# A change to a kernel

A Trainium2 kernel in Tile for eight cores. Each change is traced through the code before it is run; then its result is given, and at the end why.

## The inputs

From the reference program:

~~~python
D_MODEL = 1024
BATCH = 1
SEQ = 256
DEPTH = 2
GRID_W = 64
CTX_LEN = 256
MIX_WIDTH = D_MODEL
FNET_WIDTH = MIX_WIDTH // 2
FNET_GROUPS = 4
FNET_GROUP_DIM = FNET_WIDTH // FNET_GROUPS
GLA_WIDTH = MIX_WIDTH - FNET_WIDTH
GLA_HEADS = 4
GLA_DV = GLA_WIDTH // GLA_HEADS
GLA_DK = GLA_DV // 2
GLA_QK = GLA_HEADS * GLA_DK
GATE_RANK = 16
GATE_NORMALIZER = 16.0
GLA_CHUNK = 64
D_FF = 2816
N_EXPERTS = 8
TOP_K = 2
EXPERT_FF = 3584
N_DENSE = (DEPTH + 1) // 2
N_MOE = DEPTH // 2
EPS = 1e-6
SPLIT_POINTS = (FNET_WIDTH,
                FNET_WIDTH + GLA_QK,
                FNET_WIDTH + 2 * GLA_QK,
                FNET_WIDTH + 2 * GLA_QK + GLA_WIDTH,
                FNET_WIDTH + 2 * GLA_QK + 2 * GLA_WIDTH,
                FNET_WIDTH + 2 * GLA_QK + 2 * GLA_WIDTH + GATE_RANK)
IN_WIDTH = FNET_WIDTH + 2 * GLA_QK + 2 * GLA_WIDTH + 2 * GATE_RANK
kernel_name = 'hybrid_fnet_gla_moe_dit'
_drawn_inputs = setup_float32
def setup_float32(seed: int = 0) -> dict:
    key = jax.random.key(0)
    ks = jax.random.split(key, 26)
    nrm = lambda k, shape, s: jax.random.normal(k, shape, jnp.float32) * s
    D = D_MODEL
    return {
        'x': nrm(ks[0], (BATCH, SEQ, D), 1.0),
        'c': nrm(ks[1], (BATCH, D), 1.0),
        'ctx': nrm(ks[2], (BATCH, CTX_LEN, D), 1.0),
        'c_ctx': nrm(ks[3], (D,), 1.0),
        'w_mod': nrm(ks[4], (DEPTH, D, 6 * D), 0.5 * D ** -0.5),
        'b_mod': nrm(ks[5], (DEPTH, 6 * D), 0.02),
        'norm_mix_w': 1.0 + nrm(ks[6], (DEPTH, D), 0.02),
        'norm_ffn_w': 1.0 + nrm(ks[7], (DEPTH, D), 0.02),
        'w_in': nrm(ks[8], (DEPTH, D, IN_WIDTH), D ** -0.5),
        'w_gate_f': nrm(ks[9], (DEPTH, GATE_RANK, GLA_QK), GATE_RANK ** -0.5),
        'b_gate_f': nrm(ks[10], (DEPTH, GLA_QK), 0.5),
        'w_gate_b': nrm(ks[11], (DEPTH, GATE_RANK, GLA_QK), GATE_RANK ** -0.5),
        'b_gate_b': nrm(ks[12], (DEPTH, GLA_QK), 0.5),
        'gla_norm_w': 1.0 + nrm(ks[13], (DEPTH, GLA_DV), 0.02),
        'w_out': nrm(ks[14], (DEPTH, MIX_WIDTH, D), MIX_WIDTH ** -0.5),
        'ffn_w1': nrm(ks[15], (N_DENSE, D, D_FF), D ** -0.5),
        'ffn_w3': nrm(ks[16], (N_DENSE, D, D_FF), D ** -0.5),
        'ffn_w2': nrm(ks[17], (N_DENSE, D_FF, D), D_FF ** -0.5),
        'router_w': nrm(ks[18], (N_MOE, D, N_EXPERTS), D ** -0.5),
        'moe_w1': nrm(ks[19], (N_MOE, N_EXPERTS, D, EXPERT_FF), D ** -0.5),
        'moe_w3': nrm(ks[20], (N_MOE, N_EXPERTS, D, EXPERT_FF), D ** -0.5),
        'moe_w2': nrm(ks[21], (N_MOE, N_EXPERTS, EXPERT_FF, D), EXPERT_FF ** -0.5),
        'final_norm_w': 1.0 + nrm(ks[22], (D,), 0.02),
    }
def setup_float32(seed=0):
    import zlib
    import numpy as np
    out = dict(_drawn_inputs(seed))
    spreads = {}
    factors = {'norm_mix_w': 4.62, 'norm_ffn_w': 3.311, 'gla_norm_w': 8.0, 'final_norm_w': 2.83}
    for name, (base, spread) in spreads.items():
        noise = np.random.default_rng([zlib.crc32(name.encode()), seed]).standard_normal(out[name].shape)
        drawn = base * np.exp(spread * noise) if base else spread * noise
        out[name] = __import__('jax').numpy.asarray(drawn.astype(out[name].dtype))
    for name, factor in factors.items():
        out[name] = (out[name] * factor).astype(out[name].dtype)
    return out
def setup_inputs():
    return {k: jnp.asarray(v).astype(jnp.bfloat16) for k, v in setup_float32(0).items()}
~~~

## The kernel

This version passes the check below. Parts that the changes do not touch are left out, as marked.

~~~python
import numpy as np
from concourse import mybir, bass
import ml_dtypes
BF = mybir.dt.bfloat16
F32 = mybir.dt.float32
I32 = mybir.dt.int32
U16 = mybir.dt.uint16
AL = mybir.AluOpType
AF = mybir.ActivationFunctionType
AX = mybir.AxisListType
EPS = 1e-6
GROUPS = [list(range(8))]
DBG = None
def input_shard_spec():
    A = ("core_a", "core_b", "hbm")
    return {
        "x": (None, A, None),
        "ctx": (None, A, None),
        "c": (None, A),
        "c_ctx": (A,),
        "w_mod": (None, A, None),
        "ffn_w1": (None, None, A),
# ... lines 23 to 31 left out
    ident = np.eye(128)
# ... lines 33 to 56 left out
def kernel(tc, ins, outs):
# ... lines 58 to 62 left out
    def dump(name, ap):
        if DBG is None:
            return
        d = nc.dram_tensor("dbg_" + name, list(ap.shape), ap.dtype)
        nc.gpsimd.dma_start(out=d[tuple(slice(None) for _ in ap.shape)], in_=ap)
        DBG.append("dbg_" + name)
    P = tc.sbuf_pool(name="persist", bufs=1)
    pp = P.__enter__()
    PS = tc.psum_pool(name="ps", bufs=8)
    psp = PS.__enter__()
    MS = tc.manual_schedule()
    MS.__enter__()
    def psum(shape=(128, 512), dt=F32):
        return psp.tile(list(shape), dt, name="ps", tag="ps")
    V, S, T, G, SY = nc.vector, nc.scalar, nc.tensor, nc.gpsimd, nc.sync
    LNEXP = "natural_log_exp_and_others"
    SILU = "silu_and_others"
    W = tc.sbuf_pool(name="moew", bufs=1)
    wp = W.__enter__()
    E = tc.sbuf_pool(name="early", bufs=1)
    ep = E.__enter__()
    cst1 = pp.tile([128, 384], BF, name="cst1")
    cst2 = pp.tile([128, 2048], BF, name="cst2")
    core = pp.tile([128, 16], F32, name="core")
    cc = pp.tile([128, 2], BF, name="cc")
    xt = ep.tile([64, 1024], BF, name="xt", tag="sl")
    rows_a = ep.tile([96, 128], BF, name="rows_a")
    rows_n = ep.tile([16, 128], BF, name="rows_n")
    rows_b = ep.tile([28, 128], BF, name="rows_b")
    epst = pp.tile([128, 1], F32, name="epst")
    wmA = ep.tile([128, 2048], BF, name="wmA", tag="wmA")
    wg2 = pp.tile([32, 2, 128], BF, name="wg2")
    sil = pp.tile([128, 2], BF, name="sil")
    wz = pp.tile([128, 512], BF, name="wz")
    V.memset(wz[:], 0.0)
    def warm(n, cols=512):
        if n:
            t = psum()
            for _ in range(n):
                T.matmul(t[:, 0:cols], lhsT=wz[:, 0:128], rhs=wz[:, 0:cols], start=True, stop=True)
    rcvA = pp.tile([128, 8, 32], F32, name="mr_a")
    cmA = tc.collective(replica_groups=GROUPS, shared_outs=[rcvA[:]], sems=1)
    colA = cmA.__enter__()
    S.preload_act_table_set(SILU)
    S.dma_start(out=cc[:, 0:1], in_=ins["c"][0:1, :].rearrange("o p -> p o"))
    S.dma_start(out=cc[:, 1:2], in_=ins["c_ctx"][:].rearrange("(p o) -> p o", o=1))
    S.dma_start(out=rows_a[:], in_=ins["b_mod"][:, :].rearrange("l (j p) -> (l j) p", p=128))
    S.dma_start(out=rows_n[:], in_=ins["norm_mix_w"][:, :].rearrange("l (j p) -> (l j) p", p=128))
# ... lines 111 to 123 left out
    gh = gpid % 4
    G.memset(epst[:], EPS)
    def late_smalls():
        G.dma_start(out=wg2[0:16, :, 0:64], in_=ins["w_gate_f"][:, :, bass.ds(gh * 64, 64)].rearrange("l r c -> r l c"))
        G.dma_start(out=wg2[16:32, :, 64:128], in_=ins["w_gate_b"][:, :, bass.ds(gh * 64, 64)].rearrange("l r c -> r l c"))
        G.dma_start(out=rows_b[26:28, 0:64], in_=ins["b_gate_f"][:, bass.ds(gh * 64, 64)])
        G.dma_start(out=rows_b[26:28, 64:128], in_=ins["b_gate_b"][:, bass.ds(gh * 64, 64)])
        G.dma_start(out=core[:], in_=core_d[bass.ds(gpid, 1), :, :].rearrange("o p f -> (o p) f"))
        G.dma_start(out=rows_b[24:26, :], in_=ins["gla_norm_w"][:, :])
        G.dma_start(out=rows_b[0:16, :], in_=ins["norm_ffn_w"][:, :].rearrange("l (j p) -> (l j) p", p=128))
        G.dma_start(out=rows_b[16:24, :], in_=ins["final_norm_w"][:].rearrange("(j p) -> j p", p=128))
    V.memset(wg2[:], 0.0)
    ident = cst1[:, 0:128]
    ones_d = cst1[:, 128:256]
# ... lines 138 to 147 left out
    def bload(out, in_, depth=3):
# ... lines 149 to 158 left out
        for o_, i_ in cut:
            inst = SY.dma_start(out=o_, in_=i_)
            bulk.append(inst)
            if len(bulk) > depth:
                tc.add_manual_dep(
                    inst.ins, bulk[-1 - depth].ins.name,
                    mybir.DependencyInfo(mybir.DependencyClass.Sync, mybir.DependencyReason.DATA), reason="dma window")
    def load_win(l):
        w = {}
        wl = ins["w_in"][l, :, :].rearrange("(k p) c -> p k c", p=128)
        w["l"] = pp.tile([128, 8, 32], BF, name="w_l")
        w["k"] = pp.tile([128, 8, 2, 64], BF, name="w_k")
        w["q"] = pp.tile([128, 8, 2, 64], BF, name="w_q")
        w["vu"] = pp.tile([128, 8, 256], BF, name="w_vu")
        w["g"] = pp.tile([128, 8, 128], BF, name="w_g")
# ... lines 174 to 180 left out
    def dup_win(w):
        for nm in "kq":
            G.tensor_copy(w[nm][:, :, 1, :], w[nm][:, :, 0, :])
    def load_wout(l):
        wo = pp.tile([128, 2, 1024], BF, name="w_out")
        bload(wo[:, 0, :], ins["w_out"][l, bass.ds(hh * 128, 128), :])
        bload(wo[:, 1, :], ins["w_out"][l, bass.ds(hh * 128 + 512, 128), :])
        return wo
    win0 = load_win(0)
    bload(cst2[:], second_d[:, :])
    wmB = ep.tile([128, 4096], BF, name="wmB", tag="wmB")
    for q in range(2):
        bload(wmB[:, q * 2048:(q + 1) * 2048], ins["w_mod"][0, :, 2048 + q * 2048:4096 + q * 2048])
    wo0 = load_wout(0)
    wmC = ep.tile([128, 2048], BF, name="wmC", tag="wmA")
    wmD = wp.tile([128, 4096], BF, name="wmD", tag="moe_w1_4")
# ... lines 197 to 199 left out
    f1 = ep.tile([128, 8, 352], BF, name="f1")
    f3 = ep.tile([128, 8, 352], BF, name="f3")
    f2 = ep.tile([128, 3, 1024], BF, name="f2")
    for t_, nm in ((f1, "ffn_w1"), (f3, "ffn_w3")):
        src = ins[nm][0, :, :].rearrange("(k p) c -> p k c", p=128)
        for q in range(2):
            bload(t_[:, 4 * q:4 * q + 4, :], src[:, 4 * q:4 * q + 4, :])
    bload(f2[:, 0:2, :], ins["ffn_w2"][0, 0:256, :].rearrange("(k p) c -> p k c", p=128))
    bload(f2[0:96, 2, :], ins["ffn_w2"][0, 256:352, :])
    NCH = 7
    mw1, mw3, mw2 = [], [], []
    def load_moe(j, pool):
        for nm, lst in (("moe_w1", mw1), ("moe_w3", mw3)):
            t = pool.tile([128, 8, 512], BF, name=f"{nm}_{j}")
            src = ins[nm][0, 0, :, j * 512:(j + 1) * 512].rearrange("(k p) c -> p k c", p=128)
            for q in range(2):
                bload(t[:, 4 * q:4 * q + 4, :], src[:, 4 * q:4 * q + 4, :])
            lst.append(t)
    for j in range(3):
        load_moe(j, wp)
    bmT = pp.tile([128, 96], F32, name="bmT")
    nwT = pp.tile([128, 28], F32, name="nwT")
    rw = pp.tile([128, 8, 8], BF, name="rw")
    rw32 = pp.tile([128, 8, 8], F32, name="rw32")
    res = [pp.tile([128, 8, 32], F32, name=f"res{i}") for i in range(2)]
    modA = pp.tile([128, 16, 2], F32, name="modA")
    modB = pp.tile([128, 32, 2], F32, name="modB")
    modC = pp.tile([128, 48, 2], F32, name="modC")
    def exchange(dst, src, **kw):
        with tc.collective(replica_groups=GROUPS, shared_outs=[dst], sems=1) as c_:
            (recv,) = c_.sems
            c_.remote_dma_broadcast_einops(dst, src, remote_sem=recv, **kw)
            c_.wait_inc(recv, 16, acquire=[dst])
    def mod_mm(nj, pieces):
        pm = psum()
        j0 = 0
        for wt, a, b in pieces:
            for j in range(a, b):
                T.matmul(pm[:, 2 * j0:2 * j0 + 2], lhsT=wt[:, j * 128:(j + 1) * 128], rhs=sil[:], start=True, stop=True)
                j0 += 1
        return pm
    def mod_send(nj, pieces, nm, opened=None, pm=None):
        pm = pm if pm is not None else mod_mm(nj, pieces)
        snd = pp.tile([128, 2 * nj], F32, name="ms_" + nm)
        V.tensor_copy(snd[:], pm[:, 0:2 * nj])
        if opened is not None:
            cm, c_, rcv = opened
            c_.remote_dma_broadcast_einops(rcv[:], snd[:], remote_sem=c_.sems[0], repeat="R p f -> S p R f")
            c_.wait_inc(c_.sems[0], 16, acquire=[rcv[:]])
            cm.__exit__(None, None, None)
            return rcv
        rcv = ep.tile([128, 8, 2 * nj], F32, name="mr_" + nm)
        exchange(rcv[:], snd[:], repeat="R p f -> S p R f")
        return rcv
    def mod_recv(rcv, nj, bias, out):
        V.tensor_reduce(out[:].rearrange("p j v -> p (j v)"), rcv[:].rearrange("p r c -> p c r"), AX.X, AL.add)
        V.tensor_tensor(out[:], out[:], bias.unsqueeze(2).to_broadcast([128, nj, 2]), AL.add)
    pt = psum((128, 1024), BF)
    warm(6)
    mod_send(16, [(wmA, 0, 16)], "a", opened=(cmA, colA, rcvA))
    G.tensor_copy(win0["k"][:, :, 1, :], win0["k"][:, :, 0, :])
    late_smalls()
    G.tensor_copy(win0["q"][:, :, 1, :], win0["q"][:, :, 0, :])
    for dt in range(8):
        T.transpose(pt[:, dt * 64:(dt + 1) * 64], xt[:, dt * 128:(dt + 1) * 128], ident[0:64, 0:64])
    ptv = pt[:, 0:512].rearrange("p (d s t) -> p s d t", d=8, s=2)
    for i in range(2):
        V.tensor_copy(res[i][:], ptv[:, i])
    pt2 = psum((128, 1024), BF)
    T.transpose(pt2[:, 0:96], rows_a[:], ident[0:96, 0:96])
    T.transpose(pt2[:, 96:112], rows_n[:], ident[0:16, 0:16])
    nmT = pp.tile([128, 16], F32, name="nmT")
    V.tensor_copy(bmT[:], pt2[:, 0:96])
    V.tensor_copy(nmT[:], pt2[:, 96:112])
    nmix = [nmT[:, 8 * l:8 * l + 8] for l in range(2)]
    nffn = [nwT[:, 8 * l:8 + 8 * l] for l in range(2)]
    nfin = nwT[:, 16:24]
    glaw = [nwT[:, 24 + l:25 + l] for l in range(2)]
    bgate = [nwT[:, 26 + l:27 + l] for l in range(2)]
    bg40 = pp.tile([128, 2], F32, name="bg40")
    def late_rows():
        pt3 = psum((128, 1024), BF)
        T.transpose(pt3[:, 0:28], rows_b[:], ident[0:28, 0:28])
        V.tensor_copy(nwT[:], pt3[:, 0:28])
        V.tensor_scalar(bg40[:], nwT[:, 26:28], 40.0, None, AL.add)
    def gvec(a, b):
        if b <= 32:
            return modB[:, a:b, :].rearrange("p d v -> p v d")
        return modC[:, a - 32:b - 32, :].rearrange("p d v -> p v d")
    def make_ab(scv, shv, w, nm):
        A = pp.tile([128, 2, 8], F32, name="A_" + nm)
        V.scalar_tensor_tensor(A[:], scv, 1.0, w.unsqueeze(1).to_broadcast([128, 2, 8]), AL.add, AL.mult)
        B = pp.tile([128, 2, 8], F32, name="B_" + nm)
        V.tensor_copy(B[:], shv)
        return A, B
    sq = [pp.tile([128, 8, 32], BF, name=f"sq{i}") for i in range(2)]
    xa = [pp.tile([128, 8, 32], F32, name=f"xa{i}") for i in range(2)]
    rs = pp.tile([128, 2, 32], F32, name="rs")
    def bc(v, i):
        return v[:, i, :].unsqueeze(2).to_broadcast([128, 8, 32])
    def norm_stats(ids, g=None, pr=None):
        for i in ids:
            if pr is not None:
                V.tensor_tensor(xa[i][:], pr[i], bc(g, i), AL.mult)
                V.tensor_tensor(res[i][:], res[i][:], xa[i][:], AL.add)
            S.activation(sq[i][:], res[i][:], AF.Square)
        ps = psum()
        for i in ids:
            for dt in range(8):
                T.matmul(ps[:, 32 * i:32 * i + 32], lhsT=ones_d, rhs=sq[i][:, dt, :], start=dt == 0, stop=dt == 7)
        return ps
    def norm_rs(ids, ps):
        a, n = ids[0], len(ids)
        rsf = rs[:, a:a + n].rearrange("p s t -> p (s t)")
        S.activation(rsf, ps[:, 32 * a:32 * (a + n)], AF.Ln, bias=epst[:])
        S.activation(rsf, rsf, AF.Exp, scale=-0.5)
    def norm_out(ids, A, B, outs_):
        for i in ids:
            V.tensor_tensor(xa[i][:], res[i][:], bc(A, i), AL.mult)
        for i in ids:
            r = rs[:, i].unsqueeze(1).to_broadcast([128, 8, 32])
            if B is None:
                V.tensor_tensor(outs_[i], xa[i][:], r, AL.mult)
            else:
                V.tensor_tensor(xa[i][:], xa[i][:], r, AL.mult)
                V.tensor_tensor(outs_[i], xa[i][:], bc(B, i), AL.add)
    smf = pp.tile([128, 2, 128], BF, name="smf")
    smb = pp.tile([128, 2, 128], BF, name="smb")
    onesr = pp.tile([128, 258], F32, name="onesr")
    Gt = pp.tile([128, 258], F32, name="Gt")
    Q = pp.tile([128, 5], F32, name="Q")
# ... lines 331 to 334 left out
    G.memset(Q[:], 0.0)
    def more_smalls():
        G.dma_start(out=rw[:], in_=ins["router_w"][0, :, :].rearrange("(k p) e -> p k e", p=128))
    def mixing(l, hs, win, wo, tp, pre=None, mid=None, post=None):
        hm = pp.tile([128, 8, 8, 32], BF, name="hm", tag="r1")
        exchange(hm[:].rearrange("p r d t -> p r (d t)"), hs[:].rearrange("p s j d t -> p (s j) (d t)"),
                 rearrange="R p S f -> S p R f")
        hm2 = tp.tile([128, 8, 256], BF, name="hm2")
        V.tensor_copy(hm2[:].rearrange("p d (r t) -> p d r t", t=32), hm[:].rearrange("p r d t -> p d r t"))
        p_l = psum()
        for dt in range(8):
            T.matmul(p_l[0:32, 0:256], lhsT=win["l"][:, dt, :], rhs=hm[:, :, dt, :], start=dt == 0, stop=dt == 7)
        lf = tp.tile([32, 256], BF, name="lf")
        S.copy(lf[:], p_l[0:32, 0:256])
        p_k = psum()
        for dt in range(8):
            T.matmul(p_k[:, 0:256], lhsT=win["k"][:, dt].rearrange("p j c -> p (j c)"), rhs=hm[:, :, dt, :], start=dt == 0, stop=dt == 7)
        p_z = psum()
        T.matmul(p_z[:, 0:256], lhsT=wg2[:, l, :], rhs=lf[:], start=True, stop=True)
        p_vu = psum()
        for c in range(2):
            for dt in range(8):
                T.matmul(p_vu[:, c * 256:(c + 1) * 256], lhsT=hm2[:, dt, c * 128:(c + 1) * 128], rhs=win["vu"][:, dt, :], start=dt == 0, stop=dt == 7)
        p_q = psum()
        for dt in range(8):
            T.matmul(p_q[:, 0:256], lhsT=win["q"][:, dt].rearrange("p j c -> p (j c)"), rhs=hm[:, :, dt, :], start=dt == 0, stop=dt == 7)
        p_g = psum()
        for dt in range(8):
            T.matmul(p_g[:, 0:256], lhsT=win["g"][:, dt, :], rhs=hm[:, :, dt, :], start=dt == 0, stop=dt == 7)
        zc = tp.tile([128, 256], F32, name="zc")
        mz = tp.tile([128, 256], F32, name="mz")
        e = tp.tile([128, 256], F32, name="e")
        V.tensor_scalar(zc[:], p_z[:, 0:256], bgate[l], -40.0, AL.add, AL.max)
        S.activation(e[:], zc[:], AF.Exp, scale=-1.0)
        V.tensor_scalar(mz[:], p_z[:, 0:256], bg40[:, l:l + 1], 0.0, AL.add, AL.min)
        S.activation(e[:], e[:], AF.Ln, bias=1.0)
        V.scalar_tensor_tensor(Gt[0:64, 0:256], e[0:64], -1.0, mz[0:64], AL.mult, AL.add)
        V.scalar_tensor_tensor(Gt[64:128, 1:257], e[64:128], 1.0, mz[64:128], AL.mult, AL.subtract)
        Bt = tp.tile([128, 258], F32, name="Bt")
        V.tensor_tensor_scan(Bt[:, 0:257], onesr[:, 0:257], Gt[:, 0:257], 0.0, AL.mult, AL.add)
        vu = tp.tile([128, 2, 256], BF, name="vu")
        S.copy(vu[:].rearrange("p c f -> p (c f)"), p_vu[:])
        M = tp.tile([128, 2], F32, name="M")
        V.tensor_copy(M[:], Bt[:, 64:258:128][:, 0:2])
        D1 = tp.tile([128, 2, 128], F32, name="D1")
        D2 = tp.tile([128, 2, 128], F32, name="D2")
# ... lines 381 to 386 left out
        kt = tp.tile([128, 2, 128], BF, name="kt")
        qt = tp.tile([128, 2, 128], BF, name="qt")
# ... lines 389 to 394 left out
        HL = tp.tile([128, 4], F32, name="HL")
        EX = tp.tile([128, 4], F32, name="EX")
        sca = tp.tile([128, 4], F32, name="sca")
# ... lines 398 to 402 left out
        gcl = tp.tile([128, 256], F32, name="gcl")
        sg = tp.tile([128, 256], F32, name="sg")
        V.tensor_scalar(gcl[:], p_g[:, 0:256], -40.0, None, AL.max)
        p_t = psum((128, 1024), BF)
# ... lines 407 to 412 left out
        ktk = tp.tile([128, 2, 128], BF, name="ktk")
# ... lines 414 to 425 left out
        t1 = tp.tile([128, 128], F32, name="t1")
        ssnd = tp.tile([128, 128], BF, name="ssnd")
        V.tensor_scalar(t1[:], p_u[:, 0:128], EX[:, 1:2], None, AL.mult)
        V.scalar_tensor_tensor(ssnd[:], p_u[:, 128:256], sca[:, 0:1], t1[:], AL.mult, AL.add)
        srec = tp.tile([128, 8, 128], BF, name="srec")
# ... lines 431 to 447 left out
        fsb = tp.tile([128, 512], BF, name="fsb")
        S.copy(fsb[:], p_f[:])
        t2 = tp.tile([128, 128], F32, name="t2")
# ... lines 451 to 454 left out
        yF = tp.tile([128, 256], BF, name="yF")
        yG = tp.tile([128, 256], BF, name="yG")
# ... lines 457 to 461 left out
        for d2 in range(4):
# ... lines 463 to 466 left out
        Sc = tp.tile([128, 2, 128], BF, name="Sc")
# ... lines 468 to 475 left out
        osq = tp.tile([128, 256], BF, name="osq")
# ... lines 477 to 479 left out
        og = tp.tile([128, 256], F32, name="og")
        V.scalar_tensor_tensor(og[:], p_o[:, 0:256], glaw[l], sg[:], AL.mult, AL.mult)
        rn = tp.tile([128, 256], F32, name="rn")
# ... lines 483 to 486 left out
        psn = pp.tile([128, 8, 8, 32], BF, name="psn", tag="snd4b")
        for d2 in range(4):
            for e_ in range(2):
                dt = 2 * d2 + e_
                T.matmul(pos[d2][:, e_ * 256:(e_ + 1) * 256], lhsT=wo[:, 1, dt * 128:(dt + 1) * 128], rhs=yG[:], start=False, stop=True, skip_group_check=True)
            dst = psn[:, :, 2 * d2:2 * d2 + 2, :]
            src = pos[d2][:].rearrange("p (d s t) -> p s d t", d=2, s=8)
            if d2 % 2 == 0:
                V.tensor_copy(dst, src)
            else:
                S.copy(dst, src)
        if post is not None:
            post()
        warm(3 if post is not None else 7)
        prc = pp.tile([128, 8, 256], BF, name="prc", tag="r2")
        exchange(prc[:], psn[:].rearrange("p s d t -> p s (d t)"), rearrange="R p S f -> S p R f")
        v = prc[:].rearrange("p (s j) f -> p s j f", s=2)
        return [[v[:, s_, j, :] for j in range(4)] for s_ in range(2)]
    def sum_parts(parts):
        pr = psum()
        for j, p_ in enumerate(parts):
            T.matmul(pr[:, 0:256], lhsT=ident, rhs=p_, start=j == 0, stop=j == len(parts) - 1)
        return pr[:, 0:256].rearrange("p (d t) -> p d t", t=32)
    def send_copies(hs, i):
        (S.copy if i == 0 else V.tensor_copy)(
            hs[:, i, 1:4].rearrange("p j d t -> p j (d t)"),
            hs[:, i, 0].rearrange("p d t -> p (d t)").unsqueeze(1).to_broadcast([128, 3, 256]))
    hs = pp.tile([128, 2, 4, 8, 32], BF, name="snd4", tag="snd4")
    ps_ = norm_stats((0, 1))
    norm_rs((0, 1), ps_)
    for i in range(2):
        V.tensor_tensor(xa[i][:], res[i][:], rs[:, i].unsqueeze(1).to_broadcast([128, 8, 32]), AL.mult)
    mod_recv(rcvA, 16, bmT[:, 0:16], modA)
    mA = modA[:].rearrange("p j v -> p v j")
    AB0 = make_ab(mA[:, :, 8:16], mA[:, :, 0:8], nmix[0], "m0")
    warm(9)
    for i in range(2):
        V.tensor_tensor(xa[i][:], xa[i][:], bc(AB0[0], i), AL.mult)
        V.tensor_tensor(hs[:, i, 0], xa[i][:], bc(AB0[1], i), AL.add)
        send_copies(hs, i)
    late_rows()
    warm(6)
    gates = pp.tile([128, 4, 2, 8], F32, name="gates")
    gf = [gates[:, i] for i in range(4)]
    keep = {}
    def pre0():
        keep["pb"] = mod_mm(32, [(wmB, 0, 32)])
    def mid0():
        keep["b"] = mod_send(32, None, "b", pm=keep["pb"])
        more_smalls()
    def post0():
        keep["pc"] = mod_mm(48, [(wmC, 0, 16), (wmD, 0, 32)])
    parts = mixing(0, hs, win0, wo0, ep, pre=pre0, mid=mid0, post=post0)
    mod_recv(keep["b"], 32, bmT[:, 16:48], modB)
    ABf0 = make_ab(gvec(16, 24), gvec(8, 16), nffn[0], "f0")
    for i, a in enumerate((0, 24)):
        V.tensor_copy(gates[:, i], gvec(a, a + 8))
    warm(0)
    hf = [ep.tile([128, 8, 32], BF, name=f"hf{i}") for i in range(2)]
    pr = [sum_parts(p_) for p_ in parts]
    ps_ = norm_stats((0, 1), gf[0], pr)
    norm_rs((0, 1), ps_)
    S.preload_act_table_set(SILU)
    norm_out((0, 1), ABf0[0], ABf0[1], [t[:] for t in hf])
    dump("res0", res[0][:])
    win1 = load_win(1)
    wo1 = load_wout(1)
    for j in range(3, 5):
        load_moe(j, wp)
    ha = [ep.tile([128, 8, 8, 32], BF, name=f"ha{i}") for i in range(2)]
# ... lines 557 to 559 left out
    gT = [ep.tile([128, 3, 256], BF, name=f"gT{i}") for i in range(2)]
    ps2 = [ep.tile([128, 8, 8, 32], BF, name=f"ps2_{i}", tag=("hm2", "ps2_1")[i]) for i in range(2)]
    pc2 = [None, None]
    MM = (128, 128, 96)
    def ffn_up(i):
        for m in range(3):
            mm = MM[m]
            p1, p3 = psum(), psum()
            for p_, w_ in ((p1, f1), (p3, f3)):
                for dt in range(8):
                    T.matmul(p_[0:mm, 0:256], lhsT=w_[:, dt, m * 128:m * 128 + mm], rhs=ha[i][:, :, dt, :], start=dt == 0, stop=dt == 7)
            s_ = ep.tile([128, 256], F32, name="slx", bufs=2)
            S.activation(s_[0:mm, :], p1[0:mm, 0:256], AF.Silu)
            V.tensor_tensor(gT[i][0:mm, m, :], s_[0:mm, :], p3[0:mm, 0:256], AL.mult)
    def ffn_down(i):
        for d2 in range(4):
            po = psum()
            for e_ in range(2):
                dt = 2 * d2 + e_
                for m in range(3):
                    mm = MM[m]
                    T.matmul(po[:, e_ * 256:(e_ + 1) * 256], lhsT=f2[0:mm, m, dt * 128:(dt + 1) * 128], rhs=gT[i][0:mm, m, :], start=m == 0, stop=m == 2)
            dst = ps2[i][:, :, 2 * d2:2 * d2 + 2, :]
            src = po[:].rearrange("p (d s t) -> p s d t", d=2, s=8)
            if d2 % 2 == 0:
                V.tensor_copy(dst, src)
            else:
                S.copy(dst, src)
        pc2[i] = ep.tile([128, 8, 256], BF, name=f"pc2_{i}", tag=f"ha{i}")
        exchange(pc2[i][:], ps2[i][:].rearrange("p s d t -> p s (d t)"), rearrange="R p S f -> S p R f")
    hs = pp.tile([128, 2, 4, 8, 32], BF, name="snd4", tag="snd4")
    warm(9)
    ffn_up(0)
    ffn_down(0)
# ... lines 594 to 597 left out
    AB1 = make_ab(gvec(40, 48), gvec(32, 40), nmix[1], "m1")
    ABf1 = make_ab(gvec(64, 72), gvec(56, 64), nffn[1], "f1")
    for i, a in ((2, 48), (3, 72)):
        V.tensor_copy(gates[:, i], gvec(a, a + 8))
    prx = sum_parts([pc2[0][:, j, :] for j in range(8)])
    ffn_down(1)
    for i in range(2):
        pr_ = prx if i == 0 else sum_parts([pc2[1][:, j, :] for j in range(8)])
        ps_ = norm_stats((i,), gf[1], {i: pr_})
        norm_rs((i,), ps_)
        norm_out((i,), AB1[0], AB1[1], {i: hs[:, i, 0]})
        send_copies(hs, i)
        if i == 0:
            warm(7)
        else:
            warm(16)
    dump("res1", res[0][:])
    E.__exit__(None, None, None)
    L = tc.sbuf_pool(name="late", bufs=1, reuse_waits="tile")
    lp = L.__enter__()
    for j in range(5, NCH):
        load_moe(j, lp)
    def load_w2(j):
        if j < 1:
            t = lp.tile([128, 4, 1024], BF, name=f"moe_w2_{j}")
        else:
            t = wp.tile([128, 4, 1024], BF, name=f"moe_w2_{j}", tag=("moe_w1_0", "moe_w3_0", "moe_w1_1", "moe_w3_1", "moe_w1_2", "moe_w3_2")[j - 1])
        src = ins["moe_w2"][0, 0, j * 512:(j + 1) * 512, :].rearrange("(k p) c -> p k c", p=128)
        for q in range(2):
            bload(t[:, 2 * q:2 * q + 2, :], src[:, 2 * q:2 * q + 2, :])
        mw2.append(t)
    load_w2(0)
    M1 = tc.sbuf_pool(name="lmix", bufs=1, reuse_waits="tile")
    m1p = M1.__enter__()
    parts = mixing(1, hs, win1, wo1, m1p)
    V.tensor_copy(rw32[:], rw[:])
    pr = [sum_parts(parts[0])]
    dump("res2", res[0][:])
    M1.__exit__(None, None, None)
    M2 = tc.sbuf_pool(name="lmoe", bufs=1, reuse_waits="tile")
    lmain, lp = lp, M2.__enter__()
    h32 = lp.tile([128, 1, 8, 32], F32, name="h32")
    ps_ = norm_stats((0,), gf[2], pr)
    norm_rs((0,), ps_)
    norm_out((0,), ABf1[0], ABf1[1], [h32[:, 0]])
    hb = lp.tile([128, 8, 32], BF, name="hb")
    V.tensor_copy(hb[:], h32[:, 0])
    p_r = psum()
    for dt in range(8):
        T.matmul(p_r[0:32, 0:8], lhsT=h32[:, 0, dt, :], rhs=rw32[:, dt, :], start=dt == 0, stop=dt == 7)
    p_t = psum((128, 1024), BF)
    for dt in range(8):
        T.transpose(p_t[0:32, dt * 128:(dt + 1) * 128], hb[:, dt, :], ident)
    tsn = lp.tile([32, 1032], BF, name="tsn")
    lgt = lp.tile([32, 8], F32, name="lgt")
    V.tensor_copy(lgt[:], p_r[0:32, 0:8])
    top = lp.tile([32, 8], F32, name="top")
    V.max(out=top[:], in_=lgt[:])
    nt0 = lp.tile([32, 1], F32, name="nt0")
    V.tensor_scalar(nt0[:], top[:, 0:1], -1.0, None, AL.mult)
    V.tensor_copy(tsn[:, 512:1024], p_t[0:32, 512:1024])
    ex = lp.tile([32, 8], F32, name="ex")
    S.activation(ex[:], lgt[:], AF.Exp, bias=nt0[:, 0:1])
    den = lp.tile([32, 1], F32, name="den")
    S.activation(den[:], top[:, 1:2], AF.Exp, bias=nt0[:, 0:1])
    S.copy(tsn[:, 0:512], p_t[0:32, 0:512])
    cmb = lp.tile([32, 8], F32, name="cmb")
    V.tensor_scalar(den[:], den[:], 1.0, None, AL.add)
    V.reciprocal(den[:], den[:])
    V.scalar_tensor_tensor(cmb[:], lgt[:], top[:, 1:2], ex[:], AL.is_ge, AL.mult)
    V.tensor_scalar(tsn[:, 1024:1032], cmb[:], den[:, 0:1], None, AL.mult)
    ht = lp.tile([128, 2, 1032], BF, name="ht")
    exchange(ht[:], tsn[:], repeat="R (h t) f -> S (R t) h f", sizes={"t": 16})
    ysb = lp.tile([128, 8, 256], BF, name="ysb")
    sles = [lp.tile([128, 256], F32, name=f"sle{i}") for i in range(2)]
    G.memset(ysb[:], 0.0)
    for t in sles:
        G.memset(t[:], 0.0)
    S.preload_act_table_set(SILU)
    phs = [psum() for _ in range(4)]
    for t in phs:
        T.matmul(t[:], lhsT=wz[:, 0:128], rhs=wz[:], start=True, stop=True)
    warm(2)
    wcol = ht[:, :, bass.ds(vpid + 1024, 1)].rearrange("p h o -> p (h o)")
    selb = lp.tile([128, 2], BF, name="selb")
    selc = lp.tile([128, 2], F32, name="selc")
    wsel = lp.tile([128, 2], F32, name="wsel")
# ... lines 685 to 687 left out
    p_p = psum()
    T.matmul(p_p[:, 2:3], lhsT=one1, rhs=selb[:, 0:1], start=True, stop=False)
    T.matmul(p_p[:, 2:3], lhsT=one1, rhs=selb[:, 1:2], start=False, stop=True)
    T.matmul(p_p[:, 0:1], lhsT=tri, rhs=selb[:, 0:1], start=True, stop=True)
    T.matmul(p_p[:, 1:2], lhsT=tri, rhs=selb[:, 1:2], start=True, stop=False)
    T.matmul(p_p[:, 1:2], lhsT=one1, rhs=selb[:, 0:1], start=False, stop=True)
    nti = lp.tile([1, 1], I32, name="nti")
    posc = lp.tile([128, 2], F32, name="posc")
    V.tensor_copy(posc[:], p_p[:, 0:2])
    V.tensor_scalar(nti[:], p_p[0:1, 2:3], 1.0, None, AL.max)
    Pm = lp.tile([128, 2, 256], BF, name="Pm")
# ... lines 699 to 702 left out
    T.move_shape([sreg], [[(1, ntok)]])
    def dyn(ap):
        return ap.shape_from_register(sreg)
    eng_n = {}
    for E_, nm in ((V, "v"), (S, "s")):
        n_ = E_.value_load(nti[0:1, 0:1], min_val=1, max_val=256)
        r1, r2 = E_.shape_register(0), E_.shape_register(1)
        E_.move_shape([r1], [[(1, n_)]])
        E_.move_shape([r2], [[(1, n_), (256, 2)]])
        eng_n[nm] = (r1, r2)
    def evict(i, dst, src):
        if i % 2 == 0:
            V.tensor_copy(dst.shape_from_register(eng_n["v"][1]), src.shape_from_register(eng_n["v"][1]))
        else:
            S.activation(dst.shape_from_register(eng_n["s"][1]), src.shape_from_register(eng_n["s"][1]), AF.Copy)
    xg = lp.tile([128, 8, 256], BF, name="xg")
    for d2 in range(4):
        pg = psum()
        for e_ in range(2):
            dt = 2 * d2 + e_
            for c in range(2):
                T.matmul(dyn(pg[:, e_ * 256:(e_ + 1) * 256]), lhsT=ht[:, c, dt * 128:(dt + 1) * 128], rhs=dyn(Pm[:, c, :]), start=c == 0, stop=c == 1)
        evict(d2, xg[:, 2 * d2:2 * d2 + 2, :].rearrange("p d n -> p (d n)"), pg[:])
    PT = lp.tile([128, 2, 8, 2, 16], BF, name="PT")
    def scatter_matrix():
        for c in range(2):
            V.tensor_scalar(Pm[:, c, :], Pm[:, c, :], wsel[:, c:c + 1], None, AL.mult)
        p_q = psum((128, 1024), BF)
        for j in range(2):
            for c in range(2):
                T.transpose(p_q[:, (2 * j + c) * 128:(2 * j + c + 1) * 128], Pm[:, c, j * 128:(j + 1) * 128], ident)
        V.tensor_copy(PT[:].rearrange("p j r h t -> p j h r t"), p_q[:, 0:512].rearrange("p (j h r t) -> p j h r t", j=2, h=2, r=8))
    hT = lp.tile([128, 28, 256], BF, name="hT")
    for f in range(28):
        j, i = divmod(f, 4)
        ph = phs[f % 4]
        for half, w in enumerate((mw1[j], mw3[j])):
            for dt in range(8):
                T.matmul(dyn(ph[:, half * 256:(half + 1) * 256]), lhsT=w[:, dt, i * 128:(i + 1) * 128], rhs=dyn(xg[:, dt, :]), start=dt == 0, stop=dt == 7)
        s_ = sles[f % 2]
        S.activation(s_[:].shape_from_register(eng_n["s"][0]), ph[:, 0:256].shape_from_register(eng_n["s"][0]), AF.Silu)
        V.tensor_tensor(hT[:, f, :], s_[:], ph[:, 256:512], AL.mult)
        if f == 3:
            scatter_matrix()
    S.preload_act_table_set(LNEXP)
    for j in range(1, 7):
        load_w2(j)
    py = [psum() for _ in range(4)]
    for f in range(28):
        j, i = divmod(f, 4)
        for dt in range(8):
            T.matmul(dyn(py[dt // 2][:, (dt % 2) * 256:(dt % 2) * 256 + 256]), lhsT=mw2[j][:, i, dt * 128:(dt + 1) * 128], rhs=dyn(hT[:, f, :]),
                     start=(f == 0 and dt % 2 == 0), stop=f == 27, skip_group_check=True)
    for d2 in range(4):
        evict(d2, ysb[:, 2 * d2:2 * d2 + 2, :].rearrange("p d n -> p (d n)"), py[d2][:])
    ytk = lp.tile([128, 2, 1024], BF, name="ytk", tag="ht")
    for j in range(2):
        p_t = psum((128, 1024), BF)
        for dt in range(8):
            T.transpose(p_t[:, dt * 128:(dt + 1) * 128], ysb[:, dt, j * 128:(j + 1) * 128], ident)
        V.tensor_copy(ytk[:, j, 0:512], p_t[:, 0:512])
        S.copy(ytk[:, j, 512:1024], p_t[:, 512:1024])
    fsn = pp.tile([128, 8, 8, 32], BF, name="fsn", tag="snd4b")
    for d2 in range(4):
        po = psum()
        for e_ in range(2):
            dt = 2 * d2 + e_
            for j in range(2):
                T.matmul(po[:, e_ * 256:(e_ + 1) * 256], lhsT=ytk[:, j, dt * 128:(dt + 1) * 128], rhs=PT[:, j].rearrange("p r h t -> p (r h t)"), start=j == 0, stop=j == 1)
        dst = fsn[:, :, 2 * d2:2 * d2 + 2, :]
        src = po[:].rearrange("p (d s t) -> p s d t", d=2, s=8)
        if d2 % 2 == 0:
            V.tensor_copy(dst, src)
        else:
            S.copy(dst, src)
    frc = pp.tile([128, 8, 256], BF, name="frc", tag="r2")
    exchange(frc[:], fsn[:].rearrange("p s d t -> p s (d t)"), rearrange="R p S f -> S p R f")
    pr = [sum_parts([frc[:, j, :] for j in range(8)])]
    fw = lp.tile([128, 1, 8], F32, name="fw")
    V.tensor_copy(fw[:, 0, :], nfin)
    fin = lp.tile([128, 1, 8, 32], BF, name="fin", tag="hb")
    ps_ = norm_stats((0,), gf[3], pr)
    norm_rs((0,), ps_)
    norm_out((0,), fw, None, [fin[:, 0]])
    p_t = psum((128, 1024), BF)
    for dt in range(8):
        T.transpose(p_t[0:32, dt * 128:(dt + 1) * 128], fin[:, 0, dt, :], ident)
    ot = lp.tile([32, 1024], BF, name="ot")
    V.tensor_copy(ot[:, 0:512], p_t[0:32, 0:512])
    S.copy(ot[:, 512:1024], p_t[0:32, 512:1024])
    oall = lp.tile([32, 8, 1024], BF, name="oall", tag="hT")
    exchange(oall[:], ot[:], repeat="R p f -> S p R f")
    SY.dma_start(out=outs[0][0, :, :].rearrange("(r t) d -> t r d", t=32), in_=oall[:])
    for p in (MS, M2, L, W, PS, P):
        p.__exit__(None, None, None)
~~~

## The check

Each version is built for the chip and then run in the instruction-level simulator with its race detector on. The run must end, and the outputs must be finite and agree with the reference within bounds. A version can fail by a data race, a semaphore race, a deadlock, NaN or inf, wrong values, a read of memory that it has not written, or a refusal by the build. The simulator fills memory that was never written with NaN and refuses most reads of bytes that still belong to an earlier tile. Tile gives a tile its slot at its first write; tiles of one tag take their slots in the order in which the code first writes them, while other ready work may be reordered; a deadlock over slots is found when the kernel is built. The race detector takes semaphore waits and drains, with what follows from them, as order. Queue order serves between TensorE's matmuls and transposes, except in the row-tile case below; on another engine it does not order a compute instruction's write after an earlier compute instruction's read, whatever the distance. It also counts as data races, when nothing orders them, two engines on one PSUM bank and 32-partition quadrant, reads included; two matmuls from different row tiles of one tiling mode into one bank and quadrant; and two Pool instructions in which different Q7 cores both read or both write the same 16 partitions, the cores being counted from each operand's start partition. A wait on an engine's compute instruction covers its earlier compute instructions. Most reads of SBUF or PSUM bytes last written under another tensor's name are refused, padding included.

## Change 1, to the kernel above

~~~diff
--- before.py
+++ after.py
@@ -221,6 +221,8 @@
     nwT = pp.tile([128, 28], F32, name="nwT")
     rw = pp.tile([128, 8, 8], BF, name="rw")
     rw32 = pp.tile([128, 8, 8], F32, name="rw32")
+    arw = pp.tile([128, 8, 8], F32, name="arw")
+    l0 = pp.tile([32, 8], F32, name="l0")
     res = [pp.tile([128, 8, 32], F32, name=f"res{i}") for i in range(2)]
     modA = pp.tile([128, 16, 2], F32, name="modA")
     modB = pp.tile([128, 32, 2], F32, name="modB")
@@ -257,9 +259,7 @@
     pt = psum((128, 1024), BF)
     warm(6)
     mod_send(16, [(wmA, 0, 16)], "a", opened=(cmA, colA, rcvA))
-    G.tensor_copy(win0["k"][:, :, 1, :], win0["k"][:, :, 0, :])
     late_smalls()
-    G.tensor_copy(win0["q"][:, :, 1, :], win0["q"][:, :, 0, :])
     for dt in range(8):
         T.transpose(pt[:, dt * 64:(dt + 1) * 64], xt[:, dt * 128:(dt + 1) * 128], ident[0:64, 0:64])
     ptv = pt[:, 0:512].rearrange("p (d s t) -> p s d t", d=8, s=2)
@@ -335,10 +335,12 @@
     G.memset(Q[:], 0.0)
     def more_smalls():
         G.dma_start(out=rw[:], in_=ins["router_w"][0, :, :].rearrange("(k p) e -> p k e", p=128))
-    def mixing(l, hs, win, wo, tp, pre=None, mid=None, post=None):
+    def mixing(l, hs, win, wo, tp, rows=None, pre=None, mid=None, post=None):
         hm = pp.tile([128, 8, 8, 32], BF, name="hm", tag="r1")
         exchange(hm[:].rearrange("p r d t -> p r (d t)"), hs[:].rearrange("p s j d t -> p (s j) (d t)"),
                  rearrange="R p S f -> S p R f")
+        if l == 0:
+            V.tensor_copy(win["q"][:, :, 1, :], win["q"][:, :, 0, :])
         hm2 = tp.tile([128, 8, 256], BF, name="hm2")
         V.tensor_copy(hm2[:].rearrange("p d (r t) -> p d r t", t=32), hm[:].rearrange("p r d t -> p d r t"))
         p_l = psum()
@@ -349,6 +351,8 @@
         p_k = psum()
         for dt in range(8):
             T.matmul(p_k[:, 0:256], lhsT=win["k"][:, dt].rearrange("p j c -> p (j c)"), rhs=hm[:, :, dt, :], start=dt == 0, stop=dt == 7)
+        if rows is not None:
+            rows()
         p_z = psum()
         T.matmul(p_z[:, 0:256], lhsT=wg2[:, l, :], rhs=lf[:], start=True, stop=True)
         p_vu = psum()
@@ -516,6 +520,7 @@
     norm_rs((0, 1), ps_)
     for i in range(2):
         V.tensor_tensor(xa[i][:], res[i][:], rs[:, i].unsqueeze(1).to_broadcast([128, 8, 32]), AL.mult)
+    V.tensor_copy(win0["k"][:, :, 1, :], win0["k"][:, :, 0, :])
     mod_recv(rcvA, 16, bmT[:, 0:16], modA)
     mA = modA[:].rearrange("p j v -> p v j")
     AB0 = make_ab(mA[:, :, 8:16], mA[:, :, 0:8], nmix[0], "m0")
@@ -524,8 +529,7 @@
         V.tensor_tensor(xa[i][:], xa[i][:], bc(AB0[0], i), AL.mult)
         V.tensor_tensor(hs[:, i, 0], xa[i][:], bc(AB0[1], i), AL.add)
         send_copies(hs, i)
-    late_rows()
-    warm(6)
+    warm(5)
     gates = pp.tile([128, 4, 2, 8], F32, name="gates")
     gf = [gates[:, i] for i in range(4)]
     keep = {}
@@ -536,7 +540,7 @@
         more_smalls()
     def post0():
         keep["pc"] = mod_mm(48, [(wmC, 0, 16), (wmD, 0, 32)])
-    parts = mixing(0, hs, win0, wo0, ep, pre=pre0, mid=mid0, post=post0)
+    parts = mixing(0, hs, win0, wo0, ep, rows=late_rows, pre=pre0, mid=mid0, post=post0)
     mod_recv(keep["b"], 32, bmT[:, 16:48], modB)
     ABf0 = make_ab(gvec(16, 24), gvec(8, 16), nffn[0], "f0")
     for i, a in enumerate((0, 24)):
@@ -599,9 +603,17 @@
     ABf1 = make_ab(gvec(64, 72), gvec(56, 64), nffn[1], "f1")
     for i, a in ((2, 48), (3, 72)):
         V.tensor_copy(gates[:, i], gvec(a, a + 8))
+    V.tensor_copy(rw32[:], rw[:])
+    V.tensor_tensor(arw[:], rw32[:], ABf1[0][:, 0, :].unsqueeze(2).to_broadcast([128, 8, 8]), AL.mult)
+    V.tensor_copy(xa[1][:], bc(ABf1[1], 0))
     prx = sum_parts([pc2[0][:, j, :] for j in range(8)])
     ffn_down(1)
+    p_l0 = psum()
+    for dt in range(8):
+        T.matmul(p_l0[0:32, 0:8], lhsT=xa[1][:, dt, :], rhs=rw32[:, dt, :], start=dt == 0, stop=dt == 7)
     for i in range(2):
+        if i == 1:
+            V.tensor_copy(l0[:], p_l0[0:32, 0:8])
         pr_ = prx if i == 0 else sum_parts([pc2[1][:, j, :] for j in range(8)])
         ps_ = norm_stats((i,), gf[1], {i: pr_})
         norm_rs((i,), ps_)
@@ -630,37 +642,41 @@
     M1 = tc.sbuf_pool(name="lmix", bufs=1, reuse_waits="tile")
     m1p = M1.__enter__()
     parts = mixing(1, hs, win1, wo1, m1p)
-    V.tensor_copy(rw32[:], rw[:])
     pr = [sum_parts(parts[0])]
     dump("res2", res[0][:])
     M1.__exit__(None, None, None)
     M2 = tc.sbuf_pool(name="lmoe", bufs=1, reuse_waits="tile")
     lmain, lp = lp, M2.__enter__()
-    h32 = lp.tile([128, 1, 8, 32], F32, name="h32")
-    ps_ = norm_stats((0,), gf[2], pr)
-    norm_rs((0,), ps_)
-    norm_out((0,), ABf1[0], ABf1[1], [h32[:, 0]])
+    ps_, p_r = None, psum()
+    V.tensor_tensor(xa[0][:], pr[0], bc(gf[2], 0), AL.mult)
+    V.tensor_tensor(res[0][:], res[0][:], xa[0][:], AL.add)
+    S.activation(sq[0][:], res[0][:], AF.Square)
+    for dt in range(8):
+        T.matmul(p_r[0:32, 0:8], lhsT=res[0][:, dt, :], rhs=arw[:, dt, :], start=dt == 0, stop=dt == 7)
     hb = lp.tile([128, 8, 32], BF, name="hb")
-    V.tensor_copy(hb[:], h32[:, 0])
-    p_r = psum()
+    V.tensor_tensor(hb[:], res[0][:], bc(ABf1[0], 0), AL.mult)
+    ps_ = psum()
     for dt in range(8):
-        T.matmul(p_r[0:32, 0:8], lhsT=h32[:, 0, dt, :], rhs=rw32[:, dt, :], start=dt == 0, stop=dt == 7)
+        T.matmul(ps_[0:32, 0:1], lhsT=sq[0][:, dt, :], rhs=ones_d[:, 0:1], start=dt == 0, stop=dt == 7)
     p_t = psum((128, 1024), BF)
     for dt in range(8):
         T.transpose(p_t[0:32, dt * 128:(dt + 1) * 128], hb[:, dt, :], ident)
+    rst = lp.tile([32, 1], F32, name="rst")
+    S.activation(rst[:], ps_[0:32, 0:1], AF.Ln, bias=epst[0:32])
+    S.activation(rst[:], rst[:], AF.Exp, scale=-0.5)
     tsn = lp.tile([32, 1032], BF, name="tsn")
     lgt = lp.tile([32, 8], F32, name="lgt")
-    V.tensor_copy(lgt[:], p_r[0:32, 0:8])
+    V.scalar_tensor_tensor(lgt[:], p_r[0:32, 0:8], rst[:, 0:1], l0[:], AL.mult, AL.add)
     top = lp.tile([32, 8], F32, name="top")
     V.max(out=top[:], in_=lgt[:])
     nt0 = lp.tile([32, 1], F32, name="nt0")
     V.tensor_scalar(nt0[:], top[:, 0:1], -1.0, None, AL.mult)
-    V.tensor_copy(tsn[:, 512:1024], p_t[0:32, 512:1024])
+    V.tensor_scalar(tsn[:, 512:1024], p_t[0:32, 512:1024], rst[:, 0:1], None, AL.mult)
     ex = lp.tile([32, 8], F32, name="ex")
     S.activation(ex[:], lgt[:], AF.Exp, bias=nt0[:, 0:1])
     den = lp.tile([32, 1], F32, name="den")
     S.activation(den[:], top[:, 1:2], AF.Exp, bias=nt0[:, 0:1])
-    S.copy(tsn[:, 0:512], p_t[0:32, 0:512])
+    S.activation(tsn[:, 0:512], p_t[0:32, 0:512], AF.Copy, scale=rst[:, 0:1])
     cmb = lp.tile([32, 8], F32, name="cmb")
     V.tensor_scalar(den[:], den[:], 1.0, None, AL.add)
     V.reciprocal(den[:], den[:])
@@ -722,7 +738,13 @@
             dt = 2 * d2 + e_
             for c in range(2):
                 T.matmul(dyn(pg[:, e_ * 256:(e_ + 1) * 256]), lhsT=ht[:, c, dt * 128:(dt + 1) * 128], rhs=dyn(Pm[:, c, :]), start=c == 0, stop=c == 1)
-        evict(d2, xg[:, 2 * d2:2 * d2 + 2, :].rearrange("p d n -> p (d n)"), pg[:])
+        for e_ in range(2):
+            dt = 2 * d2 + e_
+            dst, src, b_ = xg[:, dt, :], pg[:, e_ * 256:(e_ + 1) * 256], ABf1[1][:, 0, dt:dt + 1]
+            if d2 % 2 == 0:
+                V.tensor_scalar(dst.shape_from_register(eng_n["v"][0]), src.shape_from_register(eng_n["v"][0]), b_, None, AL.add)
+            else:
+                S.activation(dst.shape_from_register(eng_n["s"][0]), src.shape_from_register(eng_n["s"][0]), AF.Identity, bias=b_)
     PT = lp.tile([128, 2, 8, 2, 16], BF, name="PT")
     def scatter_matrix():
         for c in range(2):
@@ -748,48 +770,60 @@
     for j in range(1, 7):
         load_w2(j)
     py = [psum() for _ in range(4)]
-    for f in range(28):
+    ytk = lp.tile([128, 2, 1024], BF, name="ytk", tag="ht")
+    fsn = pp.tile([128, 8, 8, 32], BF, name="fsn", tag="snd4b")
+    def down(f, d2):
         j, i = divmod(f, 4)
-        for dt in range(8):
-            T.matmul(dyn(py[dt // 2][:, (dt % 2) * 256:(dt % 2) * 256 + 256]), lhsT=mw2[j][:, i, dt * 128:(dt + 1) * 128], rhs=dyn(hT[:, f, :]),
+        for dt in (2 * d2, 2 * d2 + 1):
+            T.matmul(dyn(py[d2][:, (dt % 2) * 256:(dt % 2) * 256 + 256]), lhsT=mw2[j][:, i, dt * 128:(dt + 1) * 128], rhs=dyn(hT[:, f, :]),
                      start=(f == 0 and dt % 2 == 0), stop=f == 27, skip_group_check=True)
-    for d2 in range(4):
-        evict(d2, ysb[:, 2 * d2:2 * d2 + 2, :].rearrange("p d n -> p (d n)"), py[d2][:])
-    ytk = lp.tile([128, 2, 1024], BF, name="ytk", tag="ht")
-    for j in range(2):
+    def to_tokens(d2):
         p_t = psum((128, 1024), BF)
-        for dt in range(8):
-            T.transpose(p_t[:, dt * 128:(dt + 1) * 128], ysb[:, dt, j * 128:(j + 1) * 128], ident)
-        V.tensor_copy(ytk[:, j, 0:512], p_t[:, 0:512])
-        S.copy(ytk[:, j, 512:1024], p_t[:, 512:1024])
-    fsn = pp.tile([128, 8, 8, 32], BF, name="fsn", tag="snd4b")
-    for d2 in range(4):
+        for j in range(2):
+            for dt in (2 * d2, 2 * d2 + 1):
+                T.transpose(p_t[:, j * 256 + (dt % 2) * 128:j * 256 + (dt % 2) * 128 + 128], ysb[:, dt, j * 128:(j + 1) * 128], ident)
+        (V.tensor_copy if d2 % 2 == 0 else S.copy)(ytk[:, :, d2 * 256:(d2 + 1) * 256], p_t[:, 0:512].rearrange("p (j c) -> p j c", j=2))
+    def scatter(d2):
         po = psum()
         for e_ in range(2):
             dt = 2 * d2 + e_
             for j in range(2):
                 T.matmul(po[:, e_ * 256:(e_ + 1) * 256], lhsT=ytk[:, j, dt * 128:(dt + 1) * 128], rhs=PT[:, j].rearrange("p r h t -> p (r h t)"), start=j == 0, stop=j == 1)
-        dst = fsn[:, :, 2 * d2:2 * d2 + 2, :]
-        src = po[:].rearrange("p (d s t) -> p s d t", d=2, s=8)
-        if d2 % 2 == 0:
-            V.tensor_copy(dst, src)
-        else:
-            S.copy(dst, src)
+        (V.tensor_copy if d2 % 2 == 0 else S.copy)(fsn[:, :, 2 * d2:2 * d2 + 2, :], po[:].rearrange("p (d s t) -> p s d t", d=2, s=8))
+    for f in range(24):
+        for d2 in range(4):
+            down(f, d2)
+    for d2 in range(4):
+        for f in range(24, 28):
+            down(f, d2)
+        evict(d2, ysb[:, 2 * d2:2 * d2 + 2, :].rearrange("p d n -> p (d n)"), py[d2][:])
+        if d2 >= 1:
+            to_tokens(d2 - 1)
+        if d2 >= 2:
+            scatter(d2 - 2)
+    to_tokens(3)
+    scatter(2)
+    scatter(3)
+    warm(9)
     frc = pp.tile([128, 8, 256], BF, name="frc", tag="r2")
     exchange(frc[:], fsn[:].rearrange("p s d t -> p s (d t)"), rearrange="R p S f -> S p R f")
     pr = [sum_parts([frc[:, j, :] for j in range(8)])]
-    fw = lp.tile([128, 1, 8], F32, name="fw")
-    V.tensor_copy(fw[:, 0, :], nfin)
-    fin = lp.tile([128, 1, 8, 32], BF, name="fin", tag="hb")
-    ps_ = norm_stats((0,), gf[3], pr)
-    norm_rs((0,), ps_)
-    norm_out((0,), fw, None, [fin[:, 0]])
+    V.tensor_tensor(xa[0][:], pr[0], bc(gf[3], 0), AL.mult)
+    V.tensor_tensor(res[0][:], res[0][:], xa[0][:], AL.add)
+    S.activation(sq[0][:], res[0][:], AF.Square)
+    fin = lp.tile([128, 8, 32], BF, name="fin", tag="hb")
+    V.tensor_tensor(fin[:], res[0][:], nfin.unsqueeze(2).to_broadcast([128, 8, 32]), AL.mult)
+    ps_ = psum()
+    for dt in range(8):
+        T.matmul(ps_[0:32, 0:1], lhsT=sq[0][:, dt, :], rhs=ones_d[:, 0:1], start=dt == 0, stop=dt == 7)
     p_t = psum((128, 1024), BF)
     for dt in range(8):
-        T.transpose(p_t[0:32, dt * 128:(dt + 1) * 128], fin[:, 0, dt, :], ident)
+        T.transpose(p_t[0:32, dt * 128:(dt + 1) * 128], fin[:, dt, :], ident)
+    S.activation(rst[:], ps_[0:32, 0:1], AF.Ln, bias=epst[0:32])
+    S.activation(rst[:], rst[:], AF.Exp, scale=-0.5)
     ot = lp.tile([32, 1024], BF, name="ot")
-    V.tensor_copy(ot[:, 0:512], p_t[0:32, 0:512])
-    S.copy(ot[:, 512:1024], p_t[0:32, 512:1024])
+    V.tensor_scalar(ot[:, 0:576], p_t[0:32, 0:576], rst[:, 0:1], None, AL.mult)
+    S.activation(ot[:, 576:1024], p_t[0:32, 576:1024], AF.Copy, scale=rst[:, 0:1])
     oall = lp.tile([32, 8, 1024], BF, name="oall", tag="hT")
     exchange(oall[:], ot[:], repeat="R p f -> S p R f")
     SY.dma_start(out=outs[0][0, :, :].rearrange("(r t) d -> t r d", t=32), in_=oall[:])
~~~

### Trace

1. Hunks in order.
- New tiles `arw` [128,8,8] F32 and `l0` [32,8] F32 in `pp`.
- The two `G.tensor_copy` duplications of `win0["k"]` and `win0["q"]` leave Pool. The q copy runs on VectorE in `mixing` when `l == 0`; the k copy runs on VectorE before `mod_recv`.
- `late_rows` moves into `mixing(0)` through `rows=`, between `p_k` and `p_z`; `warm(6)` becomes `warm(5)`.
- `rw32` is made earlier, `arw` = router × A, `xa[1]` = broadcast B, `p_l0` = B·rw, `l0` its copy.
- The MoE norm: `h32` goes, `p_r` uses `res[0]` × `arw`, `hb` is unnormalised, `ps_` is per token, `rst` [32,1] scales logits and `tsn`.
- `xg` eviction adds B per `dt`, with one-dimensional register shapes.
- The down projection is split into `down`, `to_tokens`, `scatter`, plus `warm(9)`.
- The final norm takes the same per-token form; `fw` goes.

2. Duplicate weights. Readers are `T.matmul(p_k..., lhsT=win["k"][:, dt]...)` and the `p_q` matmuls. Does each copy come before its reader in program order? The k copy precedes the `mixing` call; the q copy stands right after `exchange(hm...)`, ahead of the `p_q` loop. Source halves come from `load_win(0)`, partly left out but issued earlier. `if l == 0` leaves out layer 1, whose duplication is not in the printed lines; the diff changes nothing for `win1`. Tile's RAW tracking makes the TensorE wait, and VectorE waits only for the weight DMA, which does not depend on the exchange.

3. Does anything read `nwT` or `bg40` before the moved `late_rows`? `AB0` uses `nmix`, a view of `nmT`, written earlier. The first readers are `V.tensor_scalar(zc[:], p_z..., bgate[l], ...)` and `mz` with `bg40`, both after `rows()`. `ABf0` follows `mixing`. `rows_b` is filled by `late_smalls` long before, and `wg2` likewise.

4. PSUM slots there: `pb` if `pre` has run, then `p_l`, `p_k`, `pt3`, `p_z`, `p_vu`, `p_q`, `p_g` make eight. The next tile, `p_t`, needs a release. `p_l` is released by `S.copy(lf...)`, which `p_z` itself already waits for; `pt3` is released by `V.tensor_copy(nwT...)`, which waits only on its transpose. Neither reader stands behind a later TensorE instruction, so no cycle arises.

5. Router algebra. Old: h = res·A·rs + B, logits = Σ h·rw. New: rs·Σ res·(A·rw) + Σ B·rw. `ABf1[0][:, 0, :].unsqueeze(2)` gives [128,8,8] with k matching `rw32`'s k; variant 0 matches `bc(A, 0)` formerly. `xa[1]` holds B over 32 equal tokens, so `p_l0[0:32, 0:8]` holds one row 32 times. fp32 is paired with fp32 in both matmuls. `rw` arrives through `more_smalls` in `mid0`, well before the new `rw32` copy.

6. Is `xa[1]` overwritten before `p_l0` reads it? Its next writer is `norm_stats((1,), ...)`, after the `p_l0` matmuls in program order; Tile adds the WAR wait. The i=0 trip writes only `xa[0]`. PSUM: `prx`, four `po`, `p_l0`, the i=0 stats tile and the warm tile make eight. The next, `sum_parts` for i=1, can take `prx`, read at i=0. `l0` is copied just before it on VectorE, waiting on matmuls already issued.

7. Per-token statistics. `T.matmul(ps_[0:32, 0:1], lhsT=sq[0][:, dt, :], rhs=ones_d[:, 0:1], ...)`: stationary [128,32], moving [128,1], both bf16, output [32,1]. `ones_d` as lhsT gave the mean on all 128 partitions in the passing code, so column 0 must hold the same weight. `bias=epst[0:32]` is [32,1]. `Ln` then `Exp` with scale -0.5 gives rs on 32 partitions, which matches the partition axis of `p_r` and the transposed `p_t`.

8. Operands. `V.scalar_tensor_tensor(lgt[:], p_r..., rst[:, 0:1], l0[:], ...)` has one PSUM tensor input, a pointer scalar and an SBUF tensor, all at partition 0. The Trainium skill's PSUM page permits one PSUM tensor input and exempts pointer scalars. `AF.Copy` with a pointer scale: the Trainium skill's ScalarE page gives scale as an immediate or a per-partition pointer, while the tables page says only that Copy gets its own operand handling; the new form keeps bias out of Copy and uses `AF.Identity` where a bias is wanted. Identity is a filler function in every set, so SILU being loaded does no harm. Whether the builder restricts a Copy scale is not shown.

9. `tsn` now carries res·A·rs, and B must be added once. Gathering with `Pm` copies one token's row per column, and `xg` = `pg` + `ABf1[1][:, 0, dt:dt+1]`, feature partition p of block dt, as `hb[:, dt, :]` was laid out. With zero routed tokens, `nti` is forced to 1 and column 0 becomes B rather than 0; its `PT` weight is zero, so it adds a finite value times zero. Rounding differs by a bf16 step only.

10. Dynamic shapes: dst [128,256] and src half bank use `eng_n[...][0]`, `[(1, n_)]`, so n columns are written; `dyn(xg[:, dt, :])` reads n columns. The old form had pitch 256 and count 2, now two instructions. PSUM columns beyond n are unread. No unwritten byte is met.

11. Down projection. f=0: `down(0, d2)` starts bank d2 with dt even `start=True`, then odd without start, onto cleared bits, so it overwrites. f=12 adds in both halves. For d2=0, f=24..27 end the group, then `evict`. Every (f, dt) pair occurs once: 24×8 + 4×8 = 224 = 28×8.

12. Slots in the tail: `py` holds four, and the four `phs` slots come free after the last `hT` product, which `down(27, 0)` needs anyway. Order: evict0, evict1, tt0, evict2, tt1, sc0, evict3, tt2, sc1, tt3, sc2, sc3. `to_tokens(0)` reads `ysb` blocks 0, 1 after evict0; `scatter(0)` reads `ytk` columns 0..255 after tt0. Last: `scatter(3)` after tt3. On VectorE and ScalarE each copy waits only on earlier work. No deadlock.

13. Layout: for d2=1, j=1, dt=3 the transpose lands at 256+128=384..511; the copy sends that to `ytk[:, 1, 384:512]`, which is dt=3. Two blocks use 512 bf16, within one bank. `ytk` reuses tag `ht`, whose gather readers ended before `xg`; first write still comes after `ht`'s.

14. Final norm: `fin` = res·nfin, scaled after transpose by the new `rst`. Overwriting `rst` follows its `tsn` readers by Tile's WAR wait. `fin` keeps `hb`'s size. The 576 split covers 0..1023; V and S read one bank, a pair that Tile serialises.

15. Removed names `h32` and `fw` have no printed remaining reader. Persistent growth is about 288 bytes; the total cannot be formed.

16. No fault was found. The riskiest new access is the dynamic `xg` eviction with pointer bias, closed by the matching `dyn(xg[:, dt, :])` count and `AF.Identity`; the residual doubt lies with builder rules for `AF.Copy` scale and with unseen lines. The forecast is that the version passes.

Verdict before the run: it passes the check (chance of passing: 83 in 100).

### Result

The version was refused by the build.

~~~text
ValueError: Not enough space for pool "early" with 78.15625 kb per partition, max_allocated=0 in MemoryType.SB. There was 78.09375 kb per partition left
Pool allocated at kernel.py:83
~~~

## Trying a fix

The pool `early` needs 78.15625 kb per partition and 78.09375 kb were left: 0.0625 kb, or 64 bytes, short. `early` opens while `persist` and `moew` hold their space. The change adds two tiles to `persist`: `arw`, 8·8·4 = 256 bytes, and `l0`, 8·4 = 32 bytes, together 288. Without them 78.375 kb would be left, so the line `arw = pp.tile(...)` sets the refusal off. A repair must give back at least 64 bytes for the whole time `early` is open. Dropping `l0` alone gives only 32. `rw32` has the shape and dtype of `arw` and has no reader after the `p_l0` matmuls, so the product with `ABf1[0]` can be written over it there. Shrinking another pool's tile would touch working code.

~~~diff
--- before.py
+++ after.py
@@ -222,5 +222,4 @@
     rw = pp.tile([128, 8, 8], BF, name="rw")
     rw32 = pp.tile([128, 8, 8], F32, name="rw32")
-    arw = pp.tile([128, 8, 8], F32, name="arw")
     l0 = pp.tile([32, 8], F32, name="l0")
     res = [pp.tile([128, 8, 32], F32, name=f"res{i}") for i in range(2)]
@@ -605,5 +604,4 @@
         V.tensor_copy(gates[:, i], gvec(a, a + 8))
     V.tensor_copy(rw32[:], rw[:])
-    V.tensor_tensor(arw[:], rw32[:], ABf1[0][:, 0, :].unsqueeze(2).to_broadcast([128, 8, 8]), AL.mult)
     V.tensor_copy(xa[1][:], bc(ABf1[1], 0))
     prx = sum_parts([pc2[0][:, j, :] for j in range(8)])
@@ -615,4 +613,5 @@
         if i == 1:
             V.tensor_copy(l0[:], p_l0[0:32, 0:8])
+            V.tensor_tensor(rw32[:], rw32[:], ABf1[0][:, 0, :].unsqueeze(2).to_broadcast([128, 8, 8]), AL.mult)
         pr_ = prx if i == 0 else sum_parts([pc2[1][:, j, :] for j in range(8)])
         ps_ = norm_stats((i,), gf[1], {i: pr_})
@@ -653,5 +652,5 @@
     S.activation(sq[0][:], res[0][:], AF.Square)
     for dt in range(8):
-        T.matmul(p_r[0:32, 0:8], lhsT=res[0][:, dt, :], rhs=arw[:, dt, :], start=dt == 0, stop=dt == 7)
+        T.matmul(p_r[0:32, 0:8], lhsT=res[0][:, dt, :], rhs=rw32[:, dt, :], start=dt == 0, stop=dt == 7)
     hb = lp.tile([128, 8, 32], BF, name="hb")
     V.tensor_tensor(hb[:], res[0][:], bc(ABf1[0], 0), AL.mult)
~~~

Removing `arw` returns 256 bytes, so 78.34375 kb face the 78.15625 kb of `early`, with 192 bytes to spare. The product now overwrites `rw32` after the `p_l0` matmuls, which were issued earlier and wait for nothing behind it; Tile orders the write after their reads, and `p_r` after the write. The remaining risk is what the refusal hid: the `AF.Copy` pointer scale, the register-shaped bias evictions, and the later pools, whose printed tiles shrink. Chance of passing: 82 in 100.

The patched version passed the check.

The patched version passes, so the space fault is cured; it was not run on a chip. The patch gives up only the separate tile `arw` and an overlap: the product with `ABf1[0]` now waits for the `p_l0` matmuls. One phrase of the forecast is false: "the later pools, whose printed tiles shrink". Only `lmoe` shrinks, losing `h32` and `fw` for `rst`; the printed tiles of `late` and `lmix` are unchanged.

## Why change 1 failed

The rule that decides is the builder's space check: a pool must fit beside all pools still open. Before the change a margin of 224 bytes protected these tiles, less than `arw` alone. A tile on 32 partitions still reserves its bytes on all of them, so `l0` counts in full. The removed `h32` and `fw` gave nothing back here, for they lived in `lp`, opened after `E.__exit__`.

On a chip. The build refuses this version, so no program exists and nothing reaches a chip.

The trace in hindsight. Step 15 went wrong: "Persistent growth is about 288 bytes; the total cannot be formed." The 288 was exact, but it was never set against a margin.

The tiles printed for `ep`, padded to 32 bytes and counted once per tag, with `mr_b`, `mr_c` and two `slx`, add up to 80032 bytes, the need that the builder reports. The ten `moew` slots of 8192 make 81920, and the `pp` tiles after the change, with an `ms_c` whose send likely stands in left-out lines, make 50944. Together that is 212896, against about 208 KiB usable by the Trainium skill's SBUF page. The printed sum thus stands at about the limit, and the refusal puts it 64 bytes over. So the sum alone does not prove refusal, but it shows a total at about the limit with lines still unseen, where a pass could not be forecast at 83.

Step 16 therefore weighed the wrong risk: the patched version keeps the `AF.Copy` scale and the `xg` eviction as they were and passes.

To carry over. When a change adds tiles to a pool that stays open beside other large pools, add up all pools live together in bytes, padding included, and do not credit tiles removed from a pool that opens only after the tight one has closed.
